# A change to a kernel

A Trainium2 kernel in Tile. Each change is traced through the code before it is run; then its result is given, and at the end why.

## The inputs

From the reference program:

~~~python
D_MODEL = 2048
BATCH = 1
SEQ = 256
DEPTH = 1
FOX_HEAD_DIM = 128
FOX_WIDTH = D_MODEL // 2
FOX_HEADS = FOX_WIDTH // FOX_HEAD_DIM
RWKV_HEAD_DIM = 64
RWKV_WIDTH = D_MODEL // 2
RWKV_HEADS = RWKV_WIDTH // RWKV_HEAD_DIM
DECAY_LORA = max(32, int(round(D_MODEL ** 0.5 * 1.8 / 32)) * 32)
AAA_LORA = max(32, int(round(D_MODEL ** 0.5 * 1.8 / 32)) * 32)
Q_BLOCK = 128
RMS_EPS = 1e-6
GN_EPS = 64e-5
L2_EPS = 1e-12
FOX_SIZES = (FOX_WIDTH, FOX_WIDTH, FOX_WIDTH, FOX_WIDTH, FOX_HEADS)
RWKV_SIZES = (RWKV_WIDTH, RWKV_WIDTH, RWKV_WIDTH, RWKV_WIDTH, DECAY_LORA, AAA_LORA)
FOX_COLS = sum(FOX_SIZES)
RWKV_COLS = sum(RWKV_SIZES)
IN_COLS = FOX_COLS + RWKV_COLS + 2 * D_MODEL
CHUNK = 64
EPS = 1e-6
CONV_WIDTH = 1024
CONV_K = 3
MLA_HEADS = 16
Q_LORA = 512
KV_LORA = 512
QK_NOPE = 128
QK_ROPE = 64
V_HEAD = 128
MLA_WIDTH = MLA_HEADS * V_HEAD
ROPE_THETA = 10000.0
MEM_TOKENS = 256
MEM_HEADS = 4
MEM_HEAD_DIM = 256
MEM_WIDTH = MEM_HEADS * MEM_HEAD_DIM
def setup_inputs(seed=0):
    out = dict(first_inputs(seed))
    for name, value in second_inputs(seed + 1).items():
        if name != "x":
            out[name + "_2"] = value
    return out
def setup_inputs(seed=0):
    import zlib
    import numpy as np
    out = dict(_drawn_inputs(seed))
    spreads = {}
    factors = {'rwkv_w2': 8.0,
     'rwkv_a0': 5.337,
     'rwkv_k_k': 4.762,
     'rwkv_k_a': 3.73,
     'rwkv_r_k': 4.365,
     'rwkv_ln_w': 4.186,
     'rwkv_ln_b': 8.0,
     'norm_g_2': 4.478,
     'mla_q_norm_g_2': 40.998,
     'mla_kv_norm_g_2': 50.559,
     'mla_qn_nope_g_2': 40.382,
     'mla_qn_rope_g_2': 58.968,
     'mla_kn_nope_g_2': 48.071,
     'mla_kn_rope_g_2': 61.665,
     'mem_norm_g_2': 36.639,
     'mem_qn_g_2': 42.091,
     'mem_kn_g_2': 46.526}
    for name, (base, spread) in spreads.items():
        noise = np.random.default_rng([zlib.crc32(name.encode()), seed]).standard_normal(out[name].shape)
        drawn = base * np.exp(spread * noise) if base else spread * noise
        out[name] = __import__('jax').numpy.asarray(drawn.astype(out[name].dtype))
    for name, factor in factors.items():
        out[name] = (out[name] * factor).astype(out[name].dtype)
    return out
~~~

## The kernel

This version passes the check below. Parts that the changes do not touch are left out, as marked.

~~~python
import math
from contextlib import ExitStack
import numpy as np
import concourse.bass as bass
import concourse.tile as tile
from concourse import mybir
from concourse._compat import with_exitstack
F32 = mybir.dt.float32
F32R = mybir.dt.float32r
I32 = mybir.dt.int32
AF = mybir.ActivationFunctionType
ALU = mybir.AluOpType
AX = mybir.AxisListType
PSUM = bass.MemoryType.PSUM
DRAM = bass.MemoryType.DRAM
NEG = -1.0e30
def _tiles(start, n):
    return [[(start + 128 * i, 128)] for i in range(n)]
def weight_groups():
    g = []
    def add(name, src, k, tiles, tm=False):
        g.append({"name": name, "src": src, "kt": k // 128, "tiles": tiles, "tm": tm})
# ... lines 23 to 50 left out
    def conv(b):
        for i, nm in enumerate(("cg", "cu", "cb", "cz")):
            add(f"{nm}{b}", w, 2048, _tiles((0, 2048, 1024, 3072)[i] + 512 * b, 4), tm=True)
    def heads(h):
        if h % 2 == 0:
            add(f"qr{h // 2}", "w_uq_2", 512,
                [[(192 * (8 * (h // 2) + 2 * i + e) + 128, 64) for e in range(2)] for i in range(4)])
        add(f"qn{h}", "w_uq_2", 512, [[(192 * (4 * h + i), 128)] for i in range(4)])
        add(f"kn{h}", "w_ukv_2", 512, [[(256 * (4 * h + i), 128)] for i in range(4)])
        add(f"kv{h}", "w_ukv_2", 512, [[(256 * (4 * h + i) + 128, 128)] for i in range(4)], tm=True)
    def gated(gate, start, proj, src, k, j):
        add(f"{gate}{j}", w, 2048, _tiles(start + 512 * j, 4), tm=True)
        add(f"{proj}{j}", src, k, _tiles(512 * j, 4), tm=True)
# ... lines 64 to 101 left out
        for i, t in enumerate(e["tiles"]):
# ... lines 103 to 109 left out
PARAMS = [
# ... lines 111 to 115 left out
PCOL = {}
# ... lines 117 to 120 left out
NPAR = _o
def pack_params(inp):
    def flat(n):
        return np.asarray(inp[n]).reshape(-1)
    mix = flat("rwkv_shift_mix")
    zeros = np.zeros(128, np.float32)
    def padded(v):
        return np.concatenate([v, zeros[:128 - len(v)]])
    fb = np.zeros(128, np.float32)
    fb[96:104] = flat("fox_forget_bias")
    v = {
# ... lines 132 to 137 left out
        "qr_g": np.tile(flat("mla_qn_rope_g_2"), 2), "kn_g": flat("mla_kn_nope_g_2"),
        "kr_g": np.tile(flat("mla_kn_rope_g_2"), 2), "mem_g": flat("mem_norm_g_2"),
# ... lines 140 to 145 left out
CONSTS = [("ident", 128), ("invf", 1), ("sgn", 1), ("rmask", 128), ("cmask", 256)]
CCOL = {}
# ... lines 148 to 151 left out
NCON = _o
NCON2 = CCOL["rmask"][0]
def make_consts():
# ... lines 155 to 162 left out
    v = {
        "ident": np.eye(128), "rmask": rmask * 1.0, "cmask": np.concatenate([np.zeros((128, 128)), causal], 1),
        "invf": np.tile(inv, 4)[:, None], "sgn": np.where(s < 32, -1.0, 1.0)[:, None]
# ... lines 166 to 170 left out
SELS = [("e64", 224), ("e128", 224), ("blk", 128), ("cen", 128), ("row", 8)]
SCOL = {}
# ... lines 173 to 176 left out
NSEL = _o
def make_selectors():
    p = np.arange(128)
    x = np.arange(224) - 96
    e64 = x[None, :] // 16 == p[:, None] // 64
    e128 = np.tile(x // 32 == 0, (128, 1))
    blk = (p[:, None] // 64) == (p[None, :] // 64)
    row = (p[:, None] % 32 == np.arange(8)[None, :]) & (p[:, None] < 64)
    return np.concatenate([e64, e128, blk, np.eye(128) - blk / 64.0, row], 1).astype(np.float32)
@with_exitstack
def hybrid_kernel(ctx: ExitStack, tc: tile.TileContext, io, out):
    nc = tc.nc
    TE, ACT, DVE, POOL = nc.tensor, nc.scalar, nc.vector, nc.gpsimd
    clock = {"pe": 0.0, "dve": 0.0, "act": 0.0}
    def fsz(ap):
        n = 1
        for s in ap.shape[1:]:
            n *= s
        return n
    def tt(o, a, b, op):
        clock["dve"] += CD + fsz(o) / 960.0
        DVE.tensor_tensor(out=o, in0=a, in1=b, op=op)
    def mul(o, a, b):
        tt(o, a, b, ALU.mult)
    def add(o, a, b):
        tt(o, a, b, ALU.add)
    def sub(o, a, b):
        tt(o, a, b, ALU.subtract)
    def ts(o, a, s1, op0, s2=None, op1=None):
        clock["dve"] += CD + fsz(o) / 1920.0
        if op1 is None:
            DVE.tensor_scalar(out=o, in0=a, scalar1=s1, scalar2=None, op0=op0)
        else:
            DVE.tensor_scalar(out=o, in0=a, scalar1=s1, scalar2=s2, op0=op0, op1=op1)
    def stt(o, a, s, b, op0, op1):
        clock["dve"] += CD + fsz(o) / 960.0
        DVE.scalar_tensor_tensor(out=o, in0=a, scalar=s, in1=b, op0=op0, op1=op1)
    def vcopy(o, a):
        clock["dve"] += CD + fsz(o) / 1920.0
        DVE.tensor_copy(o, a)
    def red(o, a, op):
        clock["dve"] += CD + fsz(a) / 960.0
        DVE.tensor_reduce(out=o, in_=a, axis=AX.X, op=op)
    def act(o, a, f, scale=1.0, bias=None, accum=None):
        clock["act"] += CA + fsz(o) / 1200.0
        kw = {}
        if bias is not None:
            kw["bias"] = bias
        if accum is not None:
            kw["accum_out"] = accum
        ACT.activation(out=o, in_=a, func=f, scale=scale, **kw)
    def acopy(o, a, scale=1.0):
        act(o, a, AF.Copy, scale=scale)
    def mm(o, l, r, start=True, stop=True):
        n = fsz(o)
        clock["pe"] += max(PEF + n / 2400.0, 0.109) if l.dtype == F32R else max(n / 600.0, fsz(l) / 1200.0)
        TE.matmul(o, lhsT=l, rhs=r, start=start, stop=stop)
    cpool = ctx.enter_context(tc.tile_pool(name="const", bufs=1))
    wpool = ctx.enter_context(tc.tile_pool(name="wts", bufs=4))
    apool = ctx.enter_context(tc.tile_pool(name="acts", bufs=NA4))
    spool = ctx.enter_context(tc.tile_pool(name="small", bufs=NB1))
    gpool = ctx.enter_context(tc.tile_pool(name="gps", bufs=5, space=PSUM))
    ppool = ctx.enter_context(tc.tile_pool(name="sps", bufs=3, space=PSUM))
    dpool = ctx.enter_context(tc.tile_pool(name="scr", bufs=1, space=DRAM))
    serial = [0]
    def nm(s):
        serial[0] += 1
        return f"{s}_{serial[0]}"
    def a4(name, dt=F32):
        return apool.tile([128, 4, 256], dt, name=nm(name), tag="a4")
    def b1(name, dt=F32, shape=(128, 256)):
        return spool.tile(list(shape), dt, name=nm(name), tag="b1")
    def b2(name, dt=F32):
        return spool.tile([128, 512], dt, name=nm(name), tag="b2", bufs=NB2)
    def tiny(name, n):
        return spool.tile([128, n], F32, name=nm(name), tag="tiny", bufs=8)
    def bank(name):
        return ppool.tile([128, 512], F32, name=nm(name), tag="s")
    par = cpool.tile([128, NPAR], F32, name="par")
    con = cpool.tile([128, NCON2], F32, name="con")
    con1 = cpool.tile([128, NCON - NCON2], F32, name="con1", tag="early_late2")
    xt = [a4("xt") for _ in range(4)]
    nc.scalar.dma_start(out=par, in_=io["params"])
    def pc(n, i=0, k=1, p0=0, p1=128):
        o = PCOL[n][0]
        return par[p0:p1, o + i:o + i + k]
    def cc(n, p0=0, p1=128, c0=0, c1=None):
        o, w = CCOL[n]
        t, o = (con, o) if o < NCON2 else (con1, o - NCON2)
        return t[p0:p1, o + c0:o + (w if c1 is None else c1)]
    def sel(n, c0, c1, p1=128):
        return conr[0:p1, SCOL[n] + c0:SCOL[n] + c1]
    conr = cpool.tile([128, NSEL], F32R, name="conr")
    ones_r = conr[:, SCOL["e128"] + 96:SCOL["e128"] + 97].to_broadcast([128, 128])
    one1 = cpool.tile([128, 1], F32, name="one1")
    DVE.memset(one1, 1.0)
    ones = one1.to_broadcast([128, 128])
    ssq = bank("ssq")[:, :256]
    for _ in range(NWARM):
        TE.matmul(ssq, lhsT=ones, rhs=one1.to_broadcast([128, 256]), start=True, stop=True)
    omm = cpool.tile([128, 34], F32, name="omm")
    hw0 = cpool.tile([128, 8], F32, name="hw0")
    ha0 = cpool.tile([128, 8], F32, name="ha0")
    ka2 = cpool.tile([128, 8], F32, name="ka2")
    oka = cpool.tile([128, 8], F32, name="oka")
    qns = cpool.tile([128, 2], F32, name="qns")
    mqs = cpool.tile([128, 2], F32, name="mqs")
    def derive_params():
        mu0 = PCOL["mu_r"][0]
        ts(omm, par[:, mu0:mu0 + 34], -1.0, ALU.mult, 1.0, ALU.add)
        ts(hw0, pc("w0", 0, 8), 0.5, ALU.mult)
        ts(ha0, pc("a0", 0, 8), 0.5, ALU.mult)
        ts(ka2, pc("k_a", 0, 8), 0.5, ALU.mult)
        ts(oka, pc("k_a", 0, 8), -0.5, ALU.mult, 1.0, ALU.add)
        ts(qns, par[:, PCOL["qn_g"][0]:PCOL["qn_g"][0] + 2], 192.0 ** -0.5, ALU.mult)
        ts(mqs, pc("mqn_g", 0, 2), 256.0 ** -0.5, ALU.mult)
    MU = {"r": ("mu_r", 0), "kr": ("mu_kr", 8), "vr": ("mu_vr", 16), "zb": ("mu_zb", 24), "wd": ("mu_wd", 32), "ad": ("mu_ad", 33)}
    groups, nblk = weight_groups()
    byname = {e["name"]: e for e in groups}
    st = {"dma": 0, "conv": 0}
    raw_t, hi_t, lo_t = {}, {}, {}
    def block_at(i):
        if i >= 12:
            return i
        return 4 + 2 * (i // 3) + i % 3 - 1 if i % 3 else i // 3
    def half(p):
        return slice(512 * p, 512 * p + 512)
    def dma_to(n):
        while st["dma"] < min(n, nblk):
            i = st["dma"]
            j = block_at(i)
            raw_t[j] = wpool.tile([128, 1024], F32, name=nm("raw"), tag="raw", bufs=NRAW)
            x = i // 3
            if i == 0:
                for p in range(2):
                    nc.scalar.dma_start(out=xt[0][:, 2 * p:2 * p + 2, :], in_=io["xT"][:, 2 * p:2 * p + 2, :])
                    nc.sync.dma_start(out=raw_t[j][:, half(p)], in_=io["W"][j, :, half(p)])
            else:
                if i % 3 == 0 and x < 4:
                    nc.sync.dma_start(out=xt[x], in_=io["xT"][:, 4 * x:4 * x + 4, :])
                if i == 12:
                    nc.sync.dma_start(out=lw2f[0:96, :], in_=io["w2"])
                    nc.sync.dma_start(out=la2f[0:96, :], in_=io["a2"])
                nc.sync.dma_start(out=raw_t[j], in_=io["W"][j])
            st["dma"] += 1
    def conv_to(n):
        while st["conv"] < min(n, nblk):
            i = st["conv"]
            j = block_at(i)
            dma_to(i + 1)
            hi_t[j] = wpool.tile([128, 1024], F32R, name=nm("whi"), tag="hi", bufs=NHI)
            lo_t[j] = wpool.tile([128, 1024], F32R, name=nm("wlo"), tag="lo", bufs=NHI)
            for p in ([half(0), half(1)] if i == 0 else [slice(0, 1024)]):
                acopy(hi_t[j][:, p], raw_t[j][:, p])
                sub(lo_t[j][:, p], raw_t[j][:, p], hi_t[j][:, p].bitcast(F32))
            del raw_t[j]
            st["conv"] += 1
            dma_to(i + 1 + NRAW)
    pace = {'m': MARGIN[0], 's': SLACK[0]}
    jobs = []
    class Job:
        def __init__(self, gen):
            self.gen, self.done, self.soft, self.ready = gen, False, False, 0.0
        def step(self):
            before = dict(clock)
            try:
                self.soft = next(self.gen) == SOFT
            except StopIteration:
                self.done = True
            for e in ("dve", "act"):
                if clock[e] > before[e]:
                    self.ready = max(self.ready, clock[e] + HOP)
        def waits(self):
            return self.done or (not self.soft and clock["pe"] < self.ready)
    forced = [False]
    def lag(n=LAG):
        t = clock["pe"] + n
        while clock["pe"] < t and not forced[0]:
            yield
    def spawn(gen):
        j = Job(gen)
        jobs.append(j)
        return j
    def finish(*js):
        forced[0] = True
        while any(not j.done for j in js):
            for j in js:
                if not j.done:
                    j.step()
        forced[0] = False
        jobs[:] = [j for j in jobs if not j.done]
    def busy():
        return max(clock["dve"], clock["act"]) > clock["pe"] + pace['m']
    def pump():
        for e in ("dve", "act"):
            clock[e] = max(clock[e], clock["pe"] - pace['s'])
        for j in list(jobs[:MAXJOBS]):
            for _ in range(NSTEP):
                if busy() or j.waits():
                    break
                j.step()
                if not j.soft:
                    break
        jobs[:] = [j for j in jobs if not j.done]
    def gemm(name, pairs, evac):
        e = byname[name]
        cols, per, kt, base, nt = e["cols"], e["per"], e["kt"], e["off"], len(e["tiles"])
        step = 1
        acc = None
        for b0 in range(0, e["nb"], step):
            bl = list(range(base + b0, base + min(b0 + step, e["nb"])))
            conv_to(bl[-1] + 1)
            conv_to(bl[-1] + 1 + AHEAD)
            ks = [(b, i, (b - base) * per + i) for b in bl for i in range(per)]
            if acc is None:
                acc = [gpool.tile([128, 512], F32, name=nm(f"acc.{name}"), tag="g") for _ in range(2 if e["tm"] else nt)]
            for q in sorted({k // 4 for _, _, k in ks}):
                if (q, id(pairs[q][0])) in making:
                    finish(making.pop((q, id(pairs[q][0]))))
            if e["tm"]:
                for t in range(2):
                    for b, i, k in ks:
                        wh = hi_t[b][:, i * cols:(i + 1) * cols]
                        wl = lo_t[b][:, i * cols:(i + 1) * cols]
                        ah = pairs[k // 4][0][:, k % 4, 128 * t:128 * t + 128]
                        al = pairs[k // 4][1][:, k % 4, 128 * t:128 * t + 128]
                        mm(acc[t], ah, wh, start=k == 0, stop=False)
                        mm(acc[t], ah, wl, start=False, stop=False)
                        mm(acc[t], al, wh, start=False, stop=k == kt - 1)
                        if i == per - 1:
                            pump()
                    if ks[-1][2] == kt - 1:
                        evac(t, acc[t])
            else:
                for c in range(nt):
                    o = acc[c][:, :256]
                    for b, i, k in ks:
                        s = i * cols + 128 * c
                        wh, wl = hi_t[b][:, s:s + 128], lo_t[b][:, s:s + 128]
                        ah, al = pairs[k // 4][0][:, k % 4, :], pairs[k // 4][1][:, k % 4, :]
                        mm(o, wh, ah, start=k == 0, stop=False)
                        mm(o, wh, al, start=False, stop=False)
                        mm(o, wl, ah, start=False, stop=k == kt - 1)
                    if ks[-1][2] == kt - 1:
                        evac(c, o)
                    pump()
            for b in bl:
                del hi_t[b], lo_t[b]
    making = {}
    def tm4(t):
        return t.rearrange("p a b -> p (a b)").rearrange("p (t c) -> p t c", t=2)
    def to_pair(x, pair, gain=None):
        for i in range(2):
            ps = bank("tr").rearrange("p (c t) -> p c t", c=2)
            for c in range(2):
                for t in range(2):
                    o = 256 * i + 128 * c
                    TE.transpose(ps[:, c, 128 * t:128 * t + 128], in_=x[:, t, o:o + 128], identity=cc("ident"))
                    clock["pe"] += 0.11
            yield
            if gain is None:
                split(ps, pair[0][:, 2 * i:2 * i + 2, :], pair[1][:, 2 * i:2 * i + 2, :])
            else:
                for c in range(2):
                    k = 2 * i + c
                    acopy(pair[0][:, k, :], ps[:, c, :], scale=gain(k))
                    stt(pair[1][:, k, :], ps[:, c, :], gain(k), pair[0][:, k, :].bitcast(F32), ALU.mult, ALU.subtract)
            yield
    def make_pair(q, x, pair):
        making[q, id(pair[0])] = spawn(to_pair(x, pair))
    def split(src, hi, lo):
        acopy(hi, src)
        sub(lo, src, hi.bitcast(F32))
    def mm2(o, l, hi, lo, start=True, stop=True):
        mm(o, l, hi, start=start, stop=False)
        mm(o, l, lo, start=False, stop=stop)
    def new_pair(name):
        return a4(name + "h", F32R), a4(name + "l", F32R)
    def claim(t):
        DVE.memset(t[:, 0, 0:1].bitcast(F32) if t.dtype != F32 else t[:, 0, 0:1], 0.0)
        return t
    def out4(name, dt=F32):
        return claim(a4(name, dt))
    def out_pair(name):
        return tuple(claim(t) for t in new_pair(name))
    def rsqrt(x, y, t, g):
        ts(t.bitcast(I32), x.bitcast(I32), 1, ALU.logical_shift_right)
        ts(y.bitcast(I32), t.bitcast(I32), -1.0, ALU.mult, float(0x5F3759DF), ALU.add)
        yield SOFT
        mul(t, y, y)
        mul(t, t, x)
        yield SOFT
        ts(g, t, 0.375, ALU.mult, -1.25, ALU.add)
        mul(g, g, t)
        yield SOFT
        stt(y, g, 1.875, y, ALU.add, ALU.mult)
        mul(t, y, y)
        yield SOFT
        mul(t, t, x)
        ts(t, t, -0.5, ALU.mult, 1.5, ALU.add)
        yield SOFT
        mul(y, y, t)
    def run(gen):
        for _ in gen:
            pass
    def rs512(x, n=512):
        y, t, g = b2("rsy"), b2("rst"), b2("rsg")
        yield from rsqrt(x, y[:, :n], t[:, :n], g[:, :n])
        rs512.out = y[:, :n]
    def head_rs(sq, which, scale, eps, op=ALU.add):
        ps = bank("hs")[:, :256]
        hi, lo = a4("sqh", F32R), a4("sql", F32R)
        split(sq, hi, lo)
        yield
        for c in range(4):
            pick = sel(("e64", "e128")[which], 96 - 32 * c, 224 - 32 * c)
            mm2(ps, pick, hi[:, c, :], lo[:, c, :], c == 0, c == 3)
        yield
        del hi, lo
        ms, y, t, g = b1("hms"), b1("hy"), b1("ht"), b1("hg")
        ts(ms, ps, scale, ALU.mult, eps, op)
        yield from rsqrt(ms, y, t, g)
        d = dpool.tile([8, 256], F32, name=nm("hd"), tag="hd", bufs=4)
        out = a4("hr")
        if which:
            POOL.dma_start(out=d[0:4, :], in_=y[0:128:32, :])
            POOL.dma_start(out=out, in_=d[0:4, :].unsqueeze(0).to_broadcast([128, 4, 256]))
        else:
            POOL.dma_start(out=d, in_=y[0:128:16, :])
            for e in range(2):
                POOL.dma_start(out=out[64 * e:64 * e + 64, :, :], in_=d[e:8:2, :].unsqueeze(0).to_broadcast([64, 4, 256]))
        head_rs.out = out
        yield from lag(2 * LAG)
    lw2 = a4("lw2")
    la2 = a4("la2")
    lw2f = lw2.rearrange("p a b -> p (a b)")
    la2f = la2.rearrange("p a b -> p (a b)")
    dma_to(NRAW)
    def fold(sq, r, i):
        add(sq[:, 0:2, :], sq[:, 0:2, :], sq[:, 2:4, :])
        if i:
            add(r, r, sq[:, 0, :])
            add(r, r, sq[:, 1, :])
        else:
            add(r, sq[:, 0, :], sq[:, 1, :])
    def sumsq_start(tiles):
        ps = bank("ssq")
        r = b1("sqr")
        for i, x in enumerate(tiles):
            sq = a4("sq")
            act(sq, x, AF.Square)
            fold(sq, r, i)
            yield
        mm(ps[:, :256], ones, r)
        sumsq_start.out = ps[:, :256]
    def mean_rsqrt(ps, n, eps):
        ms = b1("ms")
        ts(ms, ps, 1.0 / n, ALU.mult, eps, ALU.add)
        y = b1("rsn")
        t, g = b1("t"), b1("g")
        yield from rsqrt(ms, y, t, g)
        mean_rsqrt.out = y
    def norm_pairs(tiles, gain, rs, name, pairs):
        for i, x in enumerate(tiles):
            f = a4("nf")
            for c in range(4):
                stt(f[:, c, :], x[:, c, :], gain(4 * i + c), rs, ALU.mult, ALU.mult)
            p = new_pair(name)
            split(f, p[0], p[1])
            pairs.append(p)
            yield
    xg = []
    r0 = b1("sqr")
    def start_tile(i):
        x = xt[i]
        p = new_pair("xg")
        xg.append(p)
        for cs in ((range(2), range(2, 4)) if i == 0 else (range(4),)):
            for c in cs:
                acopy(p[0][:, c, :], x[:, c, :], scale=pc("norm_gain", 4 * i + c))
            for c in cs:
                stt(p[1][:, c, :], x[:, c, :], pc("norm_gain", 4 * i + c), p[0].bitcast(F32)[:, c, :], ALU.mult,
                    ALU.subtract)
            if cs[0] == 0:
                conv_to(3 * i + 1)
    def start_squares(i):
        sq = a4("sq")
        act(sq, xt[i], AF.Square)
        fold(sq, r0, i)
    def shifted(dst, ps, key, c, p1=128):
        name, o = MU[key]
        acopy(dst, ps, scale=omm[0:p1, o + c:o + c + 1])
        stt(dst[:, 1:256], ps[:, 0:255], pc(name, c, 1, 0, p1), dst[:, 1:256], ALU.mult, ALU.add)
    lora = {}
    h = []
    rkv = {}
    def evac_shift(key, b):
        t = out4(key)
        rkv[key, b] = t
        def f(c, ps):
            shifted(t[:, c, :], ps, key, 4 * b + c)
        return f
    def evac_scaled(key, b):
        t, xs = out4(key), out4("xs")
        rkv[key, b] = t
        def f(c, ps):
            mul(xs[:, c, :], ps, rs)
            shifted(t[:, c, :], xs[:, c, :], key, 4 * b + c)
        return f
    acc_l = [bank("lora")[:, :256] for _ in range(2)]
    acc_r = [gpool.tile([128, 512], F32, name=nm("acc.r0"), tag="g")[:, :256] for _ in range(4)]
    for b in range(4):
# ... lines 589 to 599 left out
        for acc, cols, blocks in ((acc_l, 256, [b]), (acc_r, 512, [4 + 2 * b, 5 + 2 * b])):
            per = 1024 // cols
            for c, o in enumerate(acc):
# ... lines 603 to 610 left out
                if b == 3:
                    if cols == 256:
# ... lines 613 to 615 left out
                        shifted(lora[key], lr[:, c, :], key, 0)
                    else:
                        evac(c, o)
            for j in blocks:
                del hi_t[j], lo_t[j]
    del ssq, r0
    def start_job():
        yield from norm_pairs(xt, lambda c: pc("norm_gain", c), rs, "h", h)
        xt.clear()
    j0 = spawn(start_job())
    TH = [a4("TH") for _ in range(2)]
    TA = [a4("TA") for _ in range(2)]
    cneg = cpool.tile([128, 256], F32R, name="cneg", tag="early_late")
    ctm = cpool.tile([128, 16], F32, name="ctm")
# ... lines 630 to 681 left out
    YB = [None, None]
    def rwkv_job(b):
# ... lines 684 to 688 left out
        LW = a4("LW")
# ... lines 690 to 694 left out
        LC = a4("LC")
# ... lines 696 to 707 left out
        KK, SQ = a4("KK"), a4("SQ")
# ... lines 709 to 716 left out
        AR = [a4("AR").rearrange("p a b -> p (a b)").rearrange("p (u k s) -> p u k s", u=8, k=2) for _ in range(2)]
        BK = [a4("BK").rearrange("p a b -> p (a b)").rearrange("p (u k s) -> p u k s", u=8, k=2) for _ in range(2)]
# ... lines 719 to 725 left out
        AV = a4("AV")
# ... lines 727 to 751 left out
        BV = a4("BV")
# ... lines 753 to 762 left out
        BT = [a4("BT").rearrange("p a b -> p (a b)").rearrange("p (u k) -> p u k", u=8) for _ in range(2)]
        SV = [a4("SV").rearrange("p a b -> p (a b)").rearrange("p (u k s) -> p u k s", u=8, k=2) for _ in range(2)]
# ... lines 765 to 786 left out
        GG = []
        Ld = dpool.tile([2, 2, 16, 32, 32], F32, name=nm("Ld"), tag="Ld", bufs=2)
# ... lines 789 to 808 left out
        LB = flat(W1)[0:64, :].rearrange("p (s t) -> p s t", s=32)
        XB = flat(W2)[0:64, :].rearrange("p (t c) -> p t c", t=32)
        XT = flat(W2)[64:128, :].rearrange("p (c t) -> p c t", c=32)
# ... lines 812 to 814 left out
        YF = a4("YF").rearrange("p a b -> p (a b)").rearrange("p (u t) -> p u t", u=16)
        POOL.memset(YF, 0.0)
        yield from lag()
        for j in range(31):
            n, w = 31 - j, j + 1
            TM = b1("TM")[0:64, 0:n * w].rearrange("p (i c) -> p i c", i=n)
# ... lines 821 to 825 left out
        Xd = dpool.tile([2, 2, 16, 32, 32], F32, name=nm("Xd"), tag="Xd", bufs=2)
        Yd = dpool.tile([2, 2, 16, 32, 32], F32, name=nm("Yd"), tag="Yd", bufs=2)
        POOL.dma_start(out=Xd.rearrange("a b u s t -> (a b u) (s t)"), in_=flat(W2)[0:64, :])
        POOL.dma_start(out=Yd.rearrange("a b u s t -> (a b u) (s t)"), in_=flat(W2)[64:128, :])
        XA = b2("XA").rearrange("p (u c) -> p u c", u=16)
# ... lines 831 to 847 left out
        UA = b2("UA").rearrange("p (u c) -> p u c", u=16)
# ... lines 849 to 866 left out
        ZL = a4("ZL").rearrange("p a b -> p (a b)").rearrange("p (u v) -> p u v", u=16)
# ... lines 868 to 877 left out
        S = None
        for c in range(4):
            u_of = lambda j: 4 * j + c
            Z = ZL[:, c:16:4, :]
# ... lines 882 to 900 left out
            for i in range(2):
                for hh in range(2):
                    o = SV[i][hs[hh], c:8:4, hh, :]
                    if hh:
                        vcopy(o, sa[hs[hh], 2 * i:2 * i + 2, :])
                    else:
                        acopy(o, sa[hs[hh], 2 * i:2 * i + 2, :])
            yield
# ... lines 909 to 921 left out
            if c < 3:
                S = b1("S").rearrange("p (j v) -> p j v", j=4)
                pcb = pch.rearrange("p (j c) -> p j c", c=4)[:, :, c:c + 1].to_broadcast([128, 4, 64])
                if S_old is None:
                    mul(S, sp, pcb)
                else:
                    add(S, sp, S_old)
                    mul(S, S, pcb)
# ... lines 930 to 933 left out
        CE, SQ = a4("CE"), a4("SQ")
# ... lines 935 to 957 left out
    def evac_q(b):
        t = out4("fq")
        fq[b] = t
        return lambda c, ps: acopy(t[:, c, :], ps, scale=128.0 ** -0.5)
    def evac_copy(d, b, name):
        t = out4(name)
        d[b] = t
        return lambda c, ps: acopy(t[:, c, :], ps)
    def evac_tm(d, b, name):
        def f(t, ps):
            if t not in d:
                d[t] = a4(name).rearrange("p a b -> p (a b)")
            acopy(d[t][:, 512 * b:512 * b + 512], ps)
        return f
    def silu2(dst, ps):
        t = b1("th")
        act(t, ps, AF.Tanh, scale=0.5)
        stt(dst, t, 1.0, ps, ALU.add, ALU.mult)
    def evac_silu(d, b, name):
        t = out4(name)
        d[b] = t
        return lambda c, ps: silu2(t[:, c, :], ps)
# ... lines 980 to 993 left out
    def fox_job(b):
# ... lines 995 to 997 left out
        for i in range(4):
# ... lines 999 to 1020 left out
            PT = b2("PT")
# ... lines 1022 to 1036 left out
    def rwkv_second():
        finish_inline = jr0
        while not finish_inline.done:
            yield
        yield from rwkv_job(1)
    jr1 = spawn(rwkv_second())
    jf = []
    def evac_v(b):
        t4 = out4("fv").rearrange("p a b -> p (a b)")
        fv[b] = t4
        return lambda t, ps: acopy(t4[:, 512 * t:512 * t + 512], ps)
# ... lines 1048 to 1054 left out
    def evac_zb(b):
        t = out4("szb")
        szb[b] = t
        def f(c, ps):
            d = b1("zb")
            shifted(d, ps, "zb", 4 * b + c)
            silu2(t[:, c, :], d)
        return f
# ... lines 1063 to 1065 left out
    def gate(d):
        g = tm4(out4("gate"))
        d["g"] = g
        return lambda t, ps: act(g[:, t, :], ps, AF.Tanh, scale=0.5)
    gt = {}
    MF = []
# ... lines 1072 to 1100 left out
        def evac_pr(t, ps, mf=MF[j], g=gb[j]):
            x = b2("pr")
            stt(x, g[:, t, :], 1.0, ps, ALU.add, ALU.mult)
            add(mf[:, t, :], mf[:, t, :], x)
# ... lines 1105 to 1111 left out
    def mem_job():
        mt = []
        for i in range(4):
            t = a4("mt")
            POOL.dma_start(out=t, in_=io["memT"][:, 4 * i:4 * i + 4, :])
            mt.append(t)
        yield
        yield
        yield from sumsq_start(mt)
        yield from mean_rsqrt(sumsq_start.out, 2048.0, 1e-6)
        yield from norm_pairs(mt, lambda c: pc("mem_g", c), mean_rsqrt.out, "memn", memn)
# ... lines 1123 to 1128 left out
    def x1_sums(j, x):
        g = tm4(a4("x1g"))
        XG.append(g)
        for t in range(2):
            mul(g[:, t, :], x[:, t, :], fg[j // 2][:, j % 2, :])
            act(b2("sq1"), x[:, t, :], AF.Square, accum=sums[:, 0, t, j:j + 1])
            yield
            act(b2("sq2"), g[:, t, :], AF.Square, accum=sums[:, 1, t, j:j + 1])
        yield
# ... lines 1138 to 1142 left out
        def evac_x1(t, ps, x=x):
            stt(x[:, t, :], ps, 0.5, x[:, t, :], ALU.mult, ALU.add)
# ... lines 1145 to 1148 left out
    xbd = [dpool.tile([128, 2, 512], F32, name=nm("xbd")) for _ in range(4)]
# ... lines 1150 to 1199 left out
    cos, sin = cpool.tile([128, 256], F32, name="cos"), cpool.tile([128, 256], F32, name="sin")
# ... lines 1201 to 1246 left out
    KRh = cpool.tile([128, 256], F32R, name="KRh", tag="early_late")
    KRl2 = cpool.tile([128, 2, 256], F32R, name="KRl", tag="early_late2")
# ... lines 1249 to 1319 left out
        def evac_cb(t, ps):
            finish(jc)
            mul(g[:, t, :], g[:, t, :], ps)
# ... lines 1323 to 1325 left out
        def evac_cz(t, ps):
            x = b2("cz")
            act(x, ps, AF.Tanh, scale=0.5)
            stt(x, x, 1.0, ps, ALU.add, ALU.mult)
            stt(g[:, t, :], x, 0.5, g[:, t, :], ALU.mult, ALU.mult)
        gemm(f"cz{b}", h2, evac_cz)
        make_pair(b, g, p)
    lo = {}
    qr, qn, kn, kv = {}, {}, {}, {}
    def nope_norm(t, gain):
        sq = a4("nsq")
        act(sq, t, AF.Square)
        yield
        yield from head_rs(sq, 1, 1.0 / 128.0, 1e-6)
        stt(t, t, gain, head_rs.out, ALU.mult, ALU.mult)
        yield
    def mla_job(g):
        qt, kt_, o = qn[g], kn[g], a4("mo")
        lo[g] = o
        yield from nope_norm(qt, qns[:, 0:1])
        yield from nope_norm(kt_, pc("kn_g"))
        for i in range(4):
            hd = 4 * g + i
            q, k = qt[:, i, :], kt_[:, i, :]
            qro = qr[hd // 8][hd % 2][:, (hd % 8) // 2, :]
            ps = bank("ls")
            outs = [ps[:, 0:128], ps[:, 128:384]]
            for t, w in enumerate(outs):
                mm(w, q[:, 128 * t:128 * t + 128], k[:, 0:128 + 128 * t], start=t == 0, stop=False)
            for t, w in enumerate(outs):
                for x in (KRh, KRl[hd % 2]):
                    mm(w, qro[:, 128 * t:128 * t + 128], x[:, 0:128 + 128 * t], start=False, stop=t == 1 and x is not KRh)
            yield
            DVE.memset(ps[0:64, 64:128], NEG)
            DVE.memset(ps[0:64, 320:384], NEG)
            clock["dve"] += 0.5
            sm = b2("sm")
            parts = [sm[:, 0:128], sm[:, 128:384]]
            yield from softmax_rows([ps[:, 0:128], ps[:, 128:384]], parts, None)
            pt = bank("lpt")
            for j in range(3):
                TE.transpose(pt[:, 128 * j:128 * j + 128], in_=sm[:, 128 * j:128 * j + 128], identity=cc("ident"))
                clock["pe"] += 0.11
            yield
            PT = b2("PT")
            acopy(PT[:, 0:384], pt[:, 0:384])
            yield
            po = bank("lpo")
            v0, v1 = kv[g][:, 128 * i:128 * i + 128], kv[g][:, 512 + 128 * i:640 + 128 * i]
            mm(po[:, 0:128], v0, PT[:, 0:128])
            mm(po[:, 128:256], v0, PT[:, 128:256], start=True, stop=False)
            mm(po[:, 128:256], v1, PT[:, 256:384], start=False, stop=True)
            yield
            acopy(o[:, i, :], po[:, 0:256])
        del qn[g], kn[g], kv[g]
    jq = {}
    def q_rope_all(g):
        t = qr.pop(g)
        sq = a4("rsq")
        act(sq, t, AF.Square)
        yield
        yield from head_rs(sq, 0, 1.0 / 64.0, 1e-6)
        stt(t, t, qns[:, 1:2], head_rs.out, ALU.mult, ALU.mult)
        yield
        yield from rotate(t, 4, t)
        yield
        qr[g] = []
        for e in range(2):
            p, o = slice(64 * e, 64 * e + 64), slice(64 - 64 * e, 128 - 64 * e)
            x = a4("qro", F32R)
            acopy(x[p, :, :], t[p, :, :])
            sub(x[o, :, :], t[p, :, :], x[p, :, :].bitcast(F32))
            qr[g].append(x)
            yield
    def mla_seq(g, after):
        while any(not j.done for j in after):
            yield
        yield from mla_job(g)
    prev = []
    def head_groups(g):
        if g % 2 == 0:
            gemm(f"qr{g // 2}", lat["cq"], evac_copy(qr, g // 2, "qr"))
            jq[g // 2] = spawn(q_rope_all(g // 2))
        gemm(f"qn{g}", lat["cq"], evac_copy(qn, g, "qn"))
        gemm(f"kn{g}", lat["ckv"], evac_copy(kn, g, "kn"))
        t4 = out4("kv").rearrange("p a b -> p (a b)")
        kv[g] = t4
        gemm(f"kv{g}", lat["ckv"], lambda t, ps: acopy(t4[:, 512 * t:512 * t + 512], ps))
        prev.append(spawn(mla_seq(g, [jq[g // 2]] + prev[-1:])))
    mq, szm, om = {}, {}, []
    def mem_attn():
        yield from mem_norm(mq, lambda c: mqs[:, c:c + 1])
        for b in range(2):
            p = new_pair("om")
            for e in range(2):
                hd = 2 * b + e
                ps = bank("ms")
                for t in range(2):
                    for c in range(2):
                        mm(ps[:, 256 * t:256 * t + 256], mq[b][:, 2 * e + c, 128 * t:128 * t + 128], mk[b][:, 2 * e + c, :],
                           start=c == 0, stop=c == 1)
                    yield
                sm = b2("msm")
                parts = [sm[:, 0:256], sm[:, 256:512]]
                yield from softmax_rows([ps[:, 0:256], ps[:, 256:512]], parts, None)
                pt = bank("mpt")
                for mt in range(2):
                    for t in range(2):
                        o = 256 * mt + 128 * t
                        TE.transpose(pt[:, o:o + 128], in_=sm[:, 256 * t + 128 * mt:256 * t + 128 * mt + 128],
                                     identity=cc("ident"))
                        clock["pe"] += 0.11
                yield
                PT = b2("mPT")
                acopy(PT, pt)
                yield
                po = bank("mpo")
                for c in range(2):
                    for mt in range(2):
                        mm(po[:, 256 * c:256 * c + 256], mv[mt][:, 256 * hd + 128 * c:256 * hd + 128 * c + 128],
                           PT[:, 256 * mt:256 * mt + 256], start=mt == 0, stop=mt == 1)
                    yield
                of = b2("mof").rearrange("p (a b) -> p a b", a=2)
                cs = slice(2 * e, 2 * e + 2)
                stt(of, po.rearrange("p (a b) -> p a b", a=2), 0.5, szm[b][:, cs, :], ALU.mult, ALU.mult)
                split(of, p[0][:, cs, :], p[1][:, cs, :])
                yield
            om.append(p)
    MG = []
    def evac_gated(j):
        if j == len(MG):
            m0 = tm4(out4("mg"))
            MG.append(m0)
            return lambda t, ps: stt(m0[:, t, :], gt["g"][:, t, :], 1.0, ps, ALU.add, ALU.mult)
        mg = MG[j]
        def f(t, ps):
            x = b2("ga")
            stt(x, gt["g"][:, t, :], 1.0, ps, ALU.add, ALU.mult)
            add(mg[:, t, :], mg[:, t, :], x)
        return f
    for b in range(2):
        gemm(f"mq{b}", h2, evac_copy(mq, b, "mq"))
    for b in range(2):
        gemm(f"mz{b}", h2, evac_silu(szm, b, "szm"))
    finish(*jl2)
    finish(*jk)
    ja = spawn(mem_attn())
    head_groups(0)
    conv_groups(0)
    head_groups(1)
    conv_groups(1)
    finish(ja)
    mq.clear(), mk.clear(), mv.clear(), szm.clear()
    for j in range(4):
        gemm(f"gm{j}", h2, gate(gt))
        gemm(f"mo{j}", om, evac_gated(j))
        if j == 0:
            head_groups(2)
    om.clear()
    for j in range(4):
        gemm(f"gc{j}", h2, gate(gt))
        gemm(f"co{j}", oc, evac_gated(j))
        if j == 0:
            head_groups(3)
            lat.clear()
    oc.clear()
    finish(*prev)
    ol = []
    for j in range(4):
        p = out_pair("ol")
        ol.append(p)
        def evac_lz(c, ps, p=p, j=j):
            t = b1("lz")
            silu2(t, ps)
            stt(t, t, 0.5, lo[j][:, c, :], ALU.mult, ALU.mult)
            split(t, p[0][:, c, :], p[1][:, c, :])
        gemm(f"lz{j}", h2, evac_lz)
    lo.clear()
    mg = []
    for j in range(4):
        gemm(f"gl{j}", h2, gate(gt))
        p = out_pair("mg")
        mg.append(p)
        gemm(f"lo{j}", ol, evac_gated(j))
        make_pair(j, MG[j], p)
    MG.clear()
    ol.clear()
    h2.clear()
    def evac_out(j):
        x = tm4(a4("xo"))
        nc.gpsimd.dma_start(out=x, in_=xbd[j])
        def f(t, ps):
            stt(x[:, t, :], ps, 0.5, x[:, t, :], ALU.mult, ALU.add)
            nc.sync.dma_start(out=out[128 * t:128 * t + 128, 512 * j:512 * j + 512], in_=x[:, t, :])
        return f
    for j in range(4):
        gemm(f"w2{j}", mg, evac_out(j))
NWARM = 5
MAGIC = 12582912.0
TWO_PI = (6.28125, 0.0019350051879882812, 3.0199159819567e-07)
NA4, NB1, NB2 = 33, 7, 5
NRAW, NHI, AHEAD = 4, 4, 3
MARGIN, SLACK = (1.5, 0), (1.5, 1)
MAXJOBS, NSTEP = 3, 6
CD, CA, PEF = 0.15, 0.17, 0.0133
LAG, HOP = 5, 0.0
SOFT = 1
def kernel(**inputs):
    import concourse.bacc as bacc
    from concourse.bass_utils import run_bass_kernel_spmd
    a = {k: np.asarray(v) for k, v in inputs.items()}
    def channel_major(v):
        return np.ascontiguousarray(v.reshape(256, 16, 128).transpose(2, 1, 0))
    arrays = {
        "xT": channel_major(a["x"]),
        "xtm": np.ascontiguousarray(a["x"].reshape(2, 128, 4, 512).transpose(1, 2, 0, 3)),
        "fng": np.ascontiguousarray(np.broadcast_to(a["final_norm_gain"].reshape(1, 2048), (128, 2048))),
        "cwt": np.ascontiguousarray(np.broadcast_to(
            a["conv_w_2"].reshape(3, 2, 512).transpose(1, 0, 2)[None], (128, 2, 3, 512))),
        "memT": channel_major(a["mem_2"]),
        "pos": np.ascontiguousarray(np.broadcast_to(a["positions_2"].reshape(1, 256), (128, 256))),
        "params": pack_params(a),
        "consts": make_consts(),
        "selectors": make_selectors(),
        "w2": np.ascontiguousarray(a["rwkv_w2"].reshape(96, 1024)),
        "a2": np.ascontiguousarray(a["rwkv_a2"].reshape(96, 1024)),
        "W": pack_weights(a),
    }
    nc = bacc.Bacc("TRN2", target_bir_lowering=False, num_devices=1)
    io = {n: nc.dram_tensor(f"in_{n}", v.shape, mybir.dt.from_np(v.dtype), kind="ExternalInput").ap()
          for n, v in arrays.items()}
    out = nc.dram_tensor("out_tm", (256, 2048), F32, kind="ExternalOutput").ap()
    with tile.TileContext(nc, schedule_with_timeline_sim=True) as tc:
        hybrid_kernel(tc, io, out)
    r = run_bass_kernel_spmd(nc, [{f"in_{n}": v for n, v in arrays.items()}], core_ids=[0])
    return np.asarray(r.results[0]["out_tm"]).reshape(1, 256, 2048)
~~~

## The check

Each version is built for the chip and then run in the instruction-level simulator with its race detector on. The run must end, and the outputs must be finite and agree with the reference within bounds. A version can fail by a data race, a semaphore race, a deadlock, NaN or inf, wrong values, a read of memory that it has not written, or a refusal by the build. The simulator fills memory that was never written with NaN and refuses most reads of bytes that still belong to an earlier tile. Tile gives a tile its slot at its first write; tiles of one tag take their slots in the order in which the code first writes them, while other ready work may be reordered; a deadlock over slots is found when the kernel is built.

## Change 1, to the kernel above

~~~diff
--- before.py
+++ after.py
@@ -381,7 +381,7 @@
     def gemm(name, pairs, evac):
         e = byname[name]
         cols, per, kt, base, nt = e["cols"], e["per"], e["kt"], e["off"], len(e["tiles"])
-        step = 1
+        step = 2 if nt == 4 else 1
         acc = None
         for b0 in range(0, e["nb"], step):
             bl = list(range(base + b0, base + min(b0 + step, e["nb"])))
@@ -1523,8 +1523,8 @@
 NWARM = 5
 MAGIC = 12582912.0
 TWO_PI = (6.28125, 0.0019350051879882812, 3.0199159819567e-07)
-NA4, NB1, NB2 = 33, 7, 5
-NRAW, NHI, AHEAD = 4, 4, 3
+NA4, NB1, NB2 = 32, 7, 5
+NRAW, NHI, AHEAD = 4, 4, 2
 MARGIN, SLACK = (1.5, 0), (1.5, 1)
 MAXJOBS, NSTEP = 3, 6
 CD, CA, PEF = 0.15, 0.17, 0.0133
~~~

### Trace

1. The hunks, in order.
- `step = 2 if nt == 4 else 1`: a `gemm` on a four-tile group takes two weight blocks a pass. It touches tags `raw`, `hi`, `lo`, the `g` banks, the flags from `k`, and the number of `pump()` calls.
- `NA4` 33 to 32: one fewer `a4` slot of 4*256*4 = 4096 bytes per partition.
- `AHEAD` 3 to 2: fewer blocks converted ahead. `NRAW` and `NHI` stay at 4.

2. Block shapes. A block is [128,1024]. A four-tile group has 512 columns, so `per` is 2, and `nb` is 8 for K=2048, 4 for K=1024, 2 for K=512. All are even, so no pass of two spans a group edge; `min(b0 + step, e["nb"])` would also trim a short one.

3. Does a pass need more than four `hi` slots? First trip: `bl = [base, base+1]`, `conv_to(base+2)`, then `conv_to(base+4)`. Blocks base to base+3 are live, four tiles. Middle trip, b0=2: `conv_to(base+6)` writes base+4 and base+5 into the slots of base and base+1, whose matmuls were emitted in the previous trip and which `del hi_t[b], lo_t[b]` dropped. Last trip, b0=6: base+8 and base+9 replace base+4 and base+5. The count stays at four. With step 2, an `AHEAD` of 3 would have put five in code order; the new 2 keeps the count at four. Groups with step 1 hold three.

4. Does `raw` run ahead of its readers? Converting block i calls `dma_to(i + 1 + NRAW)` only after both readers of raw i (the `acopy` and the `sub`) are emitted. Raws i+1 to i+4 are then live, four slots as before. This relation does not contain step or `AHEAD`.

5. Accumulation flags. Token-major, first trip, K=2048: `ks` gives k = 0,1,2,3. For t=0, k=0 has `start=True`, the rest False; t=1 has its own bank. Last trip gives k = 12 to 15 and `stop` at k=15; then `evac(t, acc[t])`. Channel-major: each c owns one of four `g` tiles, and k=0 starts each once. The Trainium skill's PSUM page says a starting matmul clears written-bits over its whole bank and quadrants. Here no two groups share a bank, so the longer inner run harms no sum. For K=512, nb=2: one trip has k=0 to 3, with both start and stop.

6. Operand indices. `pairs[k // 4][0][:, k % 4, ...]`: k=0 to 3 all lie in pair 0, k=12 to 15 in pair 3. The set of q has one member per trip. `finish(making.pop(...))` therefore still precedes the first matmul that reads that pair, as for `w2{j}` reading `mg`.

7. Evacuations run after the last pass only. `evac_cb` calling `finish(jc)` meets two converted-ahead blocks, but no printed job calls `conv_to`, so it cannot disturb `hi_t`.

8. Pump count. Token-major: two calls per t per two blocks, four in all, as earlier. Channel-major: four per two blocks instead of eight. Jobs may thus be emitted later, keeping more `a4` tiles live. Explicit `finish` calls still bound the printed tail.

9. Does one fewer `a4` slot deadlock? Count the tail in code order. During `lo{j}`, j=3: `h2` 8, `ol` 8, `mg` 8, gate 1, `MG` 1 plus a pending one: about 27. In `lz`, j=3: `h2` 8, `MG` 4, `lo` at most 4, `ol` 8: 24. At `head_groups(3)` with job 2 ended: `h2` 8, `lat` 4, `oc` 4, `MG` 4, `lo` 3, rotated queries 2, q/k/v 3: 28. Job 3 starts after the `kv` gemm has read `lat`, so with `lo` still 3 and `nsq`, `sqh`, `sql` these come to 8+4+4+3+2+3+3 = 27.

10. A tighter place is `head_groups(2)`: `h2` 8, `lat` 4, `om` 4, `oc` 4, `MG` 1, `lo` 2, q/k/v 3 come to 26, and the rope job adds `qr`, `sq`, `sqh`, `sql`: 30. If head job 1 were still unfinished, its q/k/v and rotated queries would add 5 and pass 32, and 33 also. Its progress depends on the pacing clock and on left-out lines, as do the RWKV phase and `conv_groups`. No printed line forces an excess, and this is the place that remains open.

11. Space falls by 4096 bytes per partition, so no refusal follows. No new instruction form or dtype appears.

12. Weighing. The block regrouping agrees with its lookahead at exactly four slots, and the sums are the same products in one bank each. The remaining hazard is a slot deadlock in tag `a4`, possible but not shown. The riskiest new access is the `hi` write of base+4, closed by the earlier emission of block base's matmuls. The forecast is a pass, with deadlock as the main alternative.

Verdict before the run: it passes the check (chance of passing: 64 in 100).

### Result

The version passed the check.

## Why change 1 passed

A near version deadlocked:

~~~text
DeadlockException: Deadlock detected!
Tile sql_2361_14360 (needed by I-14362, InstTensorTensor from kernel.py::198) is waiting for a slot of tag 'a4' of pool 'acts' (bufs=31); all of that tag's slots are held by ckvh_1654_10368, ckvl_1655_10369, cqh_1614_10078, cql_1615_10079, h2h_1422_8745, h2h_1433_8816, h2h_1441_8881, h2h_1449_8940, h2l_1423_8746, h2l_1434_8817, h2l_1442_8882, h2l_1450_8941, kn_2296_14036, kv_2309_14114, mg_2248_13779, mg_2348_14321, mo_1894_11934, mo_2088_12941, nsq_2355_14344, och_1974_12327, och_2168_13351, ocl_1975_12328, ocl_2169_13352, omh_1842_11675, omh_1900_11965, oml_1843_11676, oml_1901_11966, qn_227 [cut]
[cut]
~~~

From that version to this one:

~~~diff
--- before.py
+++ after.py
@@ -382,5 +382,5 @@
         e = byname[name]
         cols, per, kt, base, nt = e["cols"], e["per"], e["kt"], e["off"], len(e["tiles"])
-        step = 1
+        step = 2 if nt == 4 else 1
         acc = None
         for b0 in range(0, e["nb"], step):
@@ -1524,6 +1524,6 @@
 MAGIC = 12582912.0
 TWO_PI = (6.28125, 0.0019350051879882812, 3.0199159819567e-07)
-NA4, NB1, NB2 = 31, 7, 5
-NRAW, NHI, AHEAD = 4, 5, 4
+NA4, NB1, NB2 = 32, 7, 5
+NRAW, NHI, AHEAD = 4, 4, 2
 MARGIN, SLACK = (1.5, 0), (1.5, 1)
 MAXJOBS, NSTEP = 3, 6
~~~

The deciding rule comes from the code and the message. A tile of tag `a4` takes a slot at its first write, and only `NA4` slots exist.

The tight place is `head_groups(2)`'s job inside `head_rs`, where `hi, lo = a4("sqh", F32R), a4("sql", F32R)` are written by `split`. In the near version `sql_2361_14360` finds all 31 slots held. The 28 printed holders are `lat` 4, `h2` 8, `kn`, `kv`, two `mg`, two `mo`, `nsq`, `oc` 4, `om` 4 and one `qn`. Three are cut, likely the two `qro` tiles and `sqh`. The stalled tile is the 32nd.

`om` is read until the end of the `gm`/`mo` loop, `oc` is needed later, and a second `mg` exists by then. That set fits 32 slots exactly, which is what `NA4` 32 supplies. Once `sql` is written, the matmuls free both halves. The kernel before the change had 33.

`step` 2 also changes when `pump()` emits jobs, so the passing schedule need not meet the same set. `NA4` 32 alone with the near version's `step` and `AHEAD` was not run.

The new lookahead closes too: `conv_to(bl[-1] + 1 + AHEAD)` keeps 2 + 2 = 4 `hi` tiles, equal to `NHI` 4.

On a chip. No chip run of this version is shown, and a pass in the simulator leaves that open.

The trace in hindsight. The forecast was right. Step 3 decided the weight blocks: four live tiles against four slots. Steps 9 and 10 chose the right tag and, in step 10, the right phase, but the sum there stops at 30, at the rope job with one `mg`. The later moment was not summed: two `mg`, the rotated pair and `nsq`, `sqh`, `sql` give 8+4+4+4+2+2+3+2+3 = 32. Step 10 therefore left the margin open instead of finding it zero at that set. The pass settles that this schedule fits 32. The message shows no `qn`, `kn` or `kv` of a second job among the printed holders, so the feared overlap of head job 1 is not what stalled. Step 2's block counts and step 10's pacing rest partly on left-out lines.

To carry over. When a shared tag loses a slot, sum its live tiles at the moment a late job writes its temporaries, counting every tile that is still needed later. When a loop takes more blocks per pass, check step plus lookahead against the slots of its tags.
